# Start of the V projection: gain-column load, activation warm-up, first weight and x split, and matmul order for the first contraction block

A Trainium2 kernel in Tile, reviewed for correctness before it was run.

## The reference

~~~python
import jax, jax.numpy as jnp
from jax import lax
import numpy as np
D_MODEL = 1024
BATCH = 1
SEQ = 1024
DEPTH = 1
CHUNK = 64
D_MIX = D_MODEL
D_HGRN = D_MIX // 2
D_CONV = D_MIX - D_HGRN
HGRN_HEAD_DIM = 128
HGRN_HEADS = D_HGRN // HGRN_HEAD_DIM
CONV_WIDTH = 3
CONV_GROUPS = 8
EPS = 1e-6
IN_COLS = 4 * D_HGRN + 4 * D_CONV
kernel_name = "hgrn2_shortconv_parallel_hybrid"
def rmsnorm(x, g):
    xf = x.astype(jnp.float32)
    y = xf * lax.rsqrt(jnp.mean(xf * xf, axis=-1, keepdims=True) + EPS)
    return (y * g.astype(jnp.float32)).astype(x.dtype)
def grouped_rmsnorm(x, g, n_groups):
    bsz, s, w = x.shape
    xf = x.astype(jnp.float32).reshape(bsz, s, n_groups, w // n_groups)
    y = xf * lax.rsqrt(jnp.mean(xf * xf, axis=-1, keepdims=True) + EPS)
    return (y.reshape(bsz, s, w) * g.astype(jnp.float32)).astype(x.dtype)
def hgrn2_chunkwise(q, log_f, k, v):
    bsz, s, h, dk = q.shape
    dv = v.shape[-1]
    nc = s // CHUNK
    def split(t):
        return t.reshape(bsz, nc, CHUNK, h, t.shape[-1]).transpose(0, 3, 1, 2, 4)
    q, log_f, k, v = (split(t).astype(jnp.float32) for t in (q, log_f, k, v))
    b = jnp.cumsum(log_f, axis=3)
    g = b[..., -1:, :]
    q_dec = q * jnp.exp(b)
    k_inv = k * jnp.exp(-b)
    k_end = k * jnp.exp(g - b)
    causal = jnp.tril(jnp.ones((CHUNK, CHUNK), dtype=bool))
    scores = jnp.einsum('bhnck,bhnsk->bhncs', q_dec, k_inv)
    scores = jnp.where(causal, scores, 0.0)
    o_intra = jnp.einsum('bhncs,bhnsv->bhncv', scores, v)
    chunk_update = jnp.einsum('bhnsk,bhnsv->bhnkv', k_end, v)
    chunk_decay = jnp.exp(g[..., 0, :])
    def step(state, inp):
        dec, upd = inp
        return dec[..., None] * state + upd, state
    s0 = jnp.zeros((bsz, h, dk, dv), jnp.float32)
    _, s_before = lax.scan(step, s0, (jnp.moveaxis(chunk_decay, 2, 0),
                                      jnp.moveaxis(chunk_update, 2, 0)))
    s_before = jnp.moveaxis(s_before, 0, 2)
    o_inter = jnp.einsum('bhnck,bhnkv->bhncv', q_dec, s_before)
    o = o_intra + o_inter
    return o.transpose(0, 2, 3, 1, 4).reshape(bsz, s, h, dv)
def causal_depthwise_conv(u, w):
    c = u.shape[-1]
    return lax.conv_general_dilated(
        u, w.astype(u.dtype)[:, None, :], window_strides=(1,),
        padding=[(CONV_WIDTH - 1, 0)],
        dimension_numbers=('NWC', 'WIO', 'NWC'), feature_group_count=c)
def setup_inputs(seed: int = 0) -> dict:
    key = jax.random.key(seed)
    ks = jax.random.split(key, 9)
    f32 = jnp.float32
    x = jax.random.normal(ks[0], (BATCH, SEQ, D_MODEL), f32)
    norm_gain = 1.0 + 0.02 * jax.random.normal(ks[1], (DEPTH, D_MODEL), f32)
    w_in = jax.random.normal(ks[2], (DEPTH, D_MODEL, IN_COLS), f32) * D_MODEL ** -0.5
    lb_logits = 1.0 + 0.1 * jax.random.normal(ks[3], (DEPTH + 1, D_HGRN), f32)
    conv_w = jax.random.normal(ks[4], (DEPTH, CONV_WIDTH, D_CONV), f32) * CONV_WIDTH ** -0.5
    hgrn_norm_gain = 1.0 + 0.02 * jax.random.normal(ks[5], (DEPTH, D_HGRN), f32)
    conv_norm_gain = 1.0 + 0.02 * jax.random.normal(ks[6], (DEPTH, D_CONV), f32)
    w_out = jax.random.normal(ks[7], (DEPTH, D_MIX, D_MODEL), f32) * D_MIX ** -0.5
    final_norm_gain = 1.0 + 0.02 * jax.random.normal(ks[8], (D_MODEL,), f32)
    return {"x": x, "norm_gain": norm_gain, "w_in": w_in, "lb_logits": lb_logits,
            "conv_w": conv_w, "hgrn_norm_gain": hgrn_norm_gain,
            "conv_norm_gain": conv_norm_gain, "w_out": w_out,
            "final_norm_gain": final_norm_gain}
def reference(x, norm_gain, w_in, lb_logits, conv_w, hgrn_norm_gain,
              conv_norm_gain, w_out, final_norm_gain):
    bsz, s, _ = x.shape
    lower_bounds = jnp.cumsum(jax.nn.softmax(lb_logits.astype(jnp.float32), axis=0), axis=0)
    splits = [D_HGRN, 2 * D_HGRN, 3 * D_HGRN, 4 * D_HGRN,
              4 * D_HGRN + D_CONV, 4 * D_HGRN + 2 * D_CONV, 4 * D_HGRN + 3 * D_CONV]
    for l in range(DEPTH):
        h = rmsnorm(x, norm_gain[l])
        proj = jnp.einsum('bsd,dc->bsc', h, w_in[l])
        q, f_logit, i_in, z_a, u, gate_b, gate_c, z_b = jnp.split(proj, splits, axis=-1)
        lb = lower_bounds[l]
        f = lb + (1.0 - lb) * jax.nn.sigmoid(f_logit.astype(jnp.float32))
        log_f = jnp.log(f)
        k = 1.0 - f
        hs = (bsz, s, HGRN_HEADS, HGRN_HEAD_DIM)
        o_a = hgrn2_chunkwise(q.reshape(hs), log_f.reshape(hs), k.reshape(hs), i_in.reshape(hs))
        o_a = grouped_rmsnorm(o_a.reshape(bsz, s, D_HGRN).astype(x.dtype),
                              hgrn_norm_gain[l], HGRN_HEADS)
        o_a = o_a * jax.nn.silu(z_a)
        y_b = gate_b * causal_depthwise_conv(gate_c * u, conv_w[l])
        o_b = grouped_rmsnorm(y_b, conv_norm_gain[l], CONV_GROUPS) * jax.nn.silu(z_b)
        mixed = jnp.concatenate([o_a, o_b], axis=-1)
        x = x + jnp.einsum('bsc,cd->bsd', mixed, w_out[l])
    return rmsnorm(x, final_norm_gain)
_drawn_inputs = setup_inputs
def setup_inputs(seed=0):
    import zlib
    import numpy as np
    out = dict(_drawn_inputs(seed))
    spreads = {}
    factors = {}
    for name, (base, spread) in spreads.items():
        noise = np.random.default_rng([zlib.crc32(name.encode()), seed]).standard_normal(out[name].shape)
        drawn = base * np.exp(spread * noise) if base else spread * noise
        out[name] = __import__('jax').numpy.asarray(drawn.astype(out[name].dtype))
    for name, factor in factors.items():
        out[name] = (out[name] * factor).astype(out[name].dtype)
    return out
~~~

## The kernel before

This version passed the check below.

~~~python
import heapq
from contextlib import ExitStack
import concourse.bass as bass
import concourse.tile as tile
from concourse import mybir
from concourse.masks import make_identity
from concourse._compat import with_exitstack
F32 = mybir.dt.float32
F32R = mybir.dt.float32r
I32 = mybir.dt.int32
AF = mybir.ActivationFunctionType
ALU = mybir.AluOpType
PSUM = bass.MemoryType.PSUM
P = 128
D = 1024
S = 1024
NK = D // P
NT = S // P
W = 512
NH = 4
CH = 64
EPS = 1e-6
NWARM = 8
STEP = 16
SPACE = 7
LEAD = 5
NHL = 6
C_NG, C_HLB, C_CW, C_CG, C_HG = 0, 8, 16, 28, 32
NCOL = 36
A11, A12, A22, S1, S2, S3, S4 = range(7)
OPERAND = {"M1": (A11, "B11"), "M2": (A12, "B21"), "M3": (S4, "B22"), "M4": (A22, "T4"), "M5": (S1, "T1"),
           "M6": (S2, "T2"), "M7": (S3, "T3")}
ORDER = ["M1", "M5", "M2", "M6", "M3", "M4", "M7"]
NPLAIN = 2
PLAIN = ["P5", "P6", "P7", "P8", "P1", "P2", "P3", "P4"]
OPERAND.update({"P1": (A11, "B11"), "P2": (A12, "B21"), "P3": (A11, "B12"), "P4": (A12, "B22"), "P5": (S3, "B11"),
                "P6": (S4, "B21"), "P7": (S3, "B12"), "P8": (S4, "B22")})
class Stream:
    def __init__(self, nc):
        self.T, self.n, self.heap, self.work, self.seq, self.last = nc.tensor, 0, [], [], 0, 0
    def mm(self, *args, **kw):
        self.T.matmul(*args, **kw)
        self.n += 1
        self.due()
        if self.heap and self.heap[0][0] <= self.n and self.n >= self.last + SPACE:
            self.last = self.n
            heapq.heappop(self.heap)[2]()
            self.due()
    def due(self):
        while self.work and self.work[0][0] <= self.n:
            heapq.heappop(self.work)[2]()
    def later(self, delay, fn):
        heapq.heappush(self.heap, (self.n + delay, self.seq, fn))
        self.seq += 1
    def at(self, delay, *fns):
        for fn in fns:
            heapq.heappush(self.work, (self.n + delay, self.seq, fn))
            self.seq += 1
    def flush(self):
        while self.heap or self.work:
            q = min((q for q in (self.work, self.heap) if q), key=lambda q: q[0][0])
            self.n = max(self.n, q[0][0])
            heapq.heappop(q)[2]()
@with_exitstack
def hybrid_block(ctx: ExitStack, tc: tile.TileContext, xT, x, wv, wpair, wout, cols, fgain, out):
    nc = tc.nc
    A, V, G, T = nc.scalar, nc.vector, nc.gpsimd, nc.tensor
    hip = ctx.enter_context(tc.tile_pool(name="hip", bufs=NHL))
    lop = ctx.enter_context(tc.tile_pool(name="lop", bufs=NHL))
    rawp = ctx.enter_context(tc.tile_pool(name="rawp", bufs=6))
    tmp = ctx.enter_context(tc.tile_pool(name="tmp", bufs=8))
    qk = ctx.enter_context(tc.tile_pool(name="qk", bufs=2))
    const = ctx.enter_context(tc.tile_pool(name="const", bufs=1))
    sm = ctx.enter_context(tc.tile_pool(name="sm", bufs=2))
    dram = ctx.enter_context(tc.tile_pool(name="dram", bufs=2, space=bass.MemoryType.DRAM))
    psa = ctx.enter_context(tc.tile_pool(name="psa", bufs=1, space=PSUM))
    psb = ctx.enter_context(tc.tile_pool(name="psb", bufs=2, space=PSUM))
    pst = ctx.enter_context(tc.tile_pool(name="pst", bufs=2, space=PSUM))
    ctx.enter_context(tc.manual_schedule(engines={mybir.EngineType.PE, mybir.EngineType.SP, mybir.EngineType.Activation, mybir.EngineType.DVE, mybir.EngineType.Pool}))
    pe = Stream(nc)
    BUFS = {"tmp": 8, "keep": 3, "cn": 3}
    def t512(name, tag="tmp"):
        return tmp.tile([P, W], F32, tag=tag, name=name, bufs=BUFS[tag])
    def bank_a(i, name):
        return psa.tile([P, W], F32, tag=f"ps{i}", name=name)
    def f32(ap):
        return ap.bitcast(F32)
    XH = const.tile([P, 7, 4, W], F32R, name="XH")
    XL = const.tile([P, 7, 4, W], F32R, name="XL")
    vo = const.tile([P, NT, W], F32, name="vo")
    mb = const.tile([P, 4, S], F32, name="mb")
    ident = const.tile([P, P], F32, name="ident")
    mask = const.tile([P, P], F32, name="mask")
    NS = 3
    scbuf = [const.tile([P, P], F32, name=f"sc{i}") for i in range(NS)]
    rst = const.tile([P, NT], F32, name="rst")
    col = const.tile([P, NCOL], F32, name="col")
    epsc = const.tile([P, 1], F32, name="epsc")
    ones = const.tile([P, 1], F32, name="ones")
    zeros = const.tile([P, 1], F32, name="zeros")
    pa = [bank_a(t, f"pv{t}") for t in range(4)]
    V.memset(zeros, 0.0)
    V.memset(epsc, EPS)
    V.memset(ones, 1.0)
    mhalf = const.tile([P, NT], F32, name="mhalf")
    V.memset(mhalf, -0.5)
    for _ in range(NWARM):
        T.matmul(pa[3][:, :P], zeros.to_broadcast([P, P]), zeros.to_broadcast([P, P]), start=True, stop=True)
    make_identity(nc, ident)
    x0 = {}
    def x_at(hf, k):
        return x0[k] if hf == 0 else mb[:, k % 4, (k // 4) * W:(k // 4 + 1) * W]
    def v_parts(hf, k):
        b = ((S2, S1), (S3, S4))[hf][k // 4]
        return XH[:, b, k % 4, :], XL[:, b, k % 4, :]
    wvs = {}
    def split(hi, lo, src):
        A.copy(hi, src)
        V.tensor_tensor(lo, src, f32(hi), op=ALU.subtract)
    def load_wv(k):
        if k < 4:
            hi, lo = XH[:, A22, k, :], XL[:, A22, k, :]
        else:
            hi = hip.tile([P, W], F32R, tag="hi", name=f"wvh{k}")
            lo = lop.tile([P, W], F32R, tag="lo", name=f"wvl{k}")
        raw = rawp.tile([P, W], F32, tag="raw", name=f"wv{k}")
        nc.sync.dma_start(raw, wv[k])
        split(hi, lo, raw)
        wvs[k] = hi, lo
    V_ORDER = [range(NK), [4, 5, 6, 7, 0, 1, 2, 3]]
    def load_x(hf, k):
        if hf == 0:
            x0[k] = t512(f"x0_{k}")
        at = x_at(hf, k)
        hi, lo = v_parts(hf, k)
        g = col[:, C_NG + k:C_NG + k + 1]
        nc.sync.dma_start(at, xT[k, :, hf * W:(hf + 1) * W])
        if hf == 0 and k == 0:
            nc.sync.dma_start(col, cols)
        A.activation(hi, at, AF.Copy, scale=g)
        V.scalar_tensor_tensor(lo, at, g, f32(hi), op0=ALU.mult, op1=ALU.subtract)
    ssx = const.tile([P, 2, 4], F32, name="ssx")
    ssy = const.tile([P, 4], F32, name="ssy")
    def row_sum(t):
        xr = vo[:, 2 * t:2 * t + 2, :]
        nc.sync.dma_start(xr, x[t * P:(t + 1) * P, :].rearrange("p (a c) -> p a c", c=W))
        A.activation(xr, xr, AF.Square, accum_out=ssx[:, 0, t:t + 1])
    def half_row_sum(i):
        t, a = divmod(i, 2)
        xr = t512(f"xr{i}", "keep" if i < 3 else "cn") if i < 6 else qk.tile([P, W], F32, tag="kh", name=f"xr{i}")
        nc.sync.dma_start(xr, x[(4 + t) * P:(5 + t) * P, a * W:(a + 1) * W])
        A.activation(xr, xr, AF.Square, accum_out=(ssy if a else ssx[:, 1])[:, t:t + 1])
    def rsqrt(ap):
        G.tensor_tensor(ap, ap, mhalf[:, :ap.shape[1]], op=ALU.pow)
    def stats(hf):
        r = rst[:, 4 * hf:4 * hf + 4]
        if hf == 1:
            V.tensor_tensor(ssx[:, 1], ssx[:, 1], ssy, op=ALU.add)
        A.activation(r, ssx[:, hf], AF.Identity, bias=epsc, scale=1.0 / D)
        rsqrt(r)
    prs = {}
    def spread(hf):
        prs[hf] = pst.tile([P, W], F32, tag="t", name=f"pr{hf}")
        for t in range(4):
            T.transpose(prs[hf][:, t * P:(t + 1) * P], rst[:, 4 * hf + t:4 * hf + t + 1].to_broadcast([P, P]), ident)
    def normalise(hf, k):
        at = x_at(hf, k)
        V.scalar_tensor_tensor(at, at, col[:, C_NG + k:C_NG + k + 1], prs[hf], op0=ALU.mult, op1=ALU.mult)
    def split_a(b, k, fn=split):
        fn(XH[:, b, k, :], XL[:, b, k, :], x_at(*{A11: (0, k), A12: (0, k + 4), A22: (1, k + 4)}[b]))
    SUMS = {S3: ((0, 0), (0, 0), (1, 0), ALU.subtract), S1: ((1, 0), (1, 0), (1, 4), ALU.add),
            S2: ((1, 4), (1, 4), (0, 0), ALU.subtract), S4: ((0, 4), (0, 4), (1, 4), ALU.subtract)}
    def x_sum(which, k, eng):
        (h0, k0), (h1, k1), (h2, k2), op = SUMS[which]
        eng.tensor_tensor(x_at(h0, k + k0), x_at(h1, k + k1), x_at(h2, k + k2), op=op)
    def split_sum(which, k):
        h0, k0 = SUMS[which][0]
        split(XH[:, which, k, :], XL[:, which, k, :], x_at(h0, k + k0))
    def v_mms(hf, tiles, k):
        xh, xl = v_parts(hf, k)
        wh, wl = wvs[k]
        for t, p_ in enumerate(tiles):
            c = slice(t * P, (t + 1) * P)
            pe.mm(p_, xh[:, c], wh, start=(k == V_ORDER[hf][0]), stop=False)
            pe.mm(p_, xh[:, c], wl, start=False, stop=False)
            pe.mm(p_, xl[:, c], wh, start=False, stop=(k == V_ORDER[hf][-1]))
    def v_out(hf, t, p_):
        A.activation(vo[:, 4 * hf + t, :], p_, AF.Copy, scale=rst[:, 4 * hf + t:4 * hf + t + 1])
    G.memset(mask, 1.0)
    G.affine_select(out=mask, in_=mask, pattern=[[1, P]], compare_op=ALU.is_ge, fill=0.0, base=0,
                    channel_multiplier=-1)
    bones = const.tile([P, 2], F32, name="bones")
    G.memset(bones, 0.0)
    G.memset(bones[0:64, 0:1], 1.0 / 64)
    G.memset(bones[64:128, 1:2], 1.0 / 64)
    for s_ in scbuf:
        G.memset(s_, 0.0)
    pe.later(7 * 12 + 6, lambda: spread(0))
    for k in range(NK):
        load_wv(k)
        load_x(0, k)
        if 2 <= k < 6:
            row_sum(k - 2)
        if k == 6:
            stats(0)
        if k == NK - 1:
            load_x(1, V_ORDER[1][0])
            load_x(1, V_ORDER[1][1])
            half_row_sum(0)
            half_row_sum(1)
        v_mms(0, pa, k)
    lbt = const.tile([P, 4, NH], F32, name="lbt")
    l0, l1 = col[:, C_HLB:C_HLB + NH], col[:, C_HLB + NH:C_HLB + 2 * NH]
    V.tensor_tensor(lbt[:, 0], l0, l1, op=ALU.max)
    V.tensor_tensor(lbt[:, 1], l0, lbt[:, 0], op=ALU.subtract)
    V.tensor_tensor(lbt[:, 2], l1, lbt[:, 0], op=ALU.subtract)
    ex = const.tile([P, 2, NH], F32, name="ex")
    A.activation(ex, lbt[:, 1:3], AF.Exp)
    V.tensor_tensor(lbt[:, 3], ex[:, 0], ex[:, 1], op=ALU.add)
    V.reciprocal(lbt[:, 3], lbt[:, 3])
    lb = const.tile([P, NH], F32, name="lb")
    V.tensor_tensor(lb, ex[:, 0], lbt[:, 3], op=ALU.mult)
    oml = const.tile([P, NH], F32, name="oml")
    V.tensor_scalar(oml, lb, -1.0, 1.0, op0=ALU.mult, op1=ALU.add)
    npair = wpair.shape[0]
    products = [(n, m) for n in range(npair) for m in (PLAIN if n < NPLAIN else ORDER)]
    raws, sums, ops = {}, {}, {}
    prepared = {(0, name) for name in ("B11", "B21", "B12", "B22")}
    def fetch(n, *names):
        for name in names:
            raws.setdefault(n, {})[name] = rawp.tile([P, W], F32, tag="raw", name=f"{name}_{n}")
            nc.sync.dma_start(raws[n][name], wpair[n, ("B11", "B12", "B22", "B21").index(name)])
    def t_sum(n, name):
        b = raws[n]
        x, y = {"T1": ("B12", "B11"), "T2": ("B22", "T1"), "T3": ("B22", "B12"), "T4": ("B21", "T2")}[name]
        sums[n, name] = pst.tile([P, W], F32, tag="t", name=f"{name}_{n}")
        V.tensor_tensor(sums[n, name], b[x], b[y] if y in b else sums[n, y], op=ALU.subtract)
    def split_w(g):
        n, step = products[g]
        name = OPERAND[step][1]
        src = raws[n][name] if name in raws[n] else sums[n, name]
        hi = hip.tile([P, W], F32R, tag="hi", name=f"h{name}_{n}")
        lo = lop.tile([P, W], F32R, tag="lo", name=f"l{name}_{n}")
        A.copy(hi, src)
        pe.at(5, lambda: V.tensor_tensor(lo, src, f32(hi), op=ALU.subtract))
        ops[n, name] = hi, lo
    def prepare(g):
        if g >= len(products):
            return
        n, step = products[g]
        name = OPERAND[step][1]
        if (n, name) in prepared:
            return
        prepared.add((n, name))
        if name[0] == "T" and (n, name) not in sums:
            if name == "T4" and (n, "T2") not in sums:
                t_sum(n, "T2")
            t_sum(n, name)
        pe.at(14 if name[0] == "T" else 6, lambda: split_w(g))
        if n + 1 < npair and step in ("M6", "M7"):
            some = {"M6": ("B11", "B12", "B21"), "M7": ("B22",)}[step]
            pe.at(4, lambda: fetch(n + 1, *[b for b in some if b not in raws.get(n + 1, {})]))
    def product(ps, a, w, first, last=True, resumed=False):
        wh_, wl_ = w
        more = {} if not resumed else {"skip_group_check": True}
        for k in range(4):
            c = slice(k * P, (k + 1) * P)
            pe.mm(ps, wh_[:, c], XH[:, a, k, :], start=(first and k == 0), stop=False, **more)
            pe.mm(ps, wh_[:, c], XL[:, a, k, :], start=False, stop=False, **more)
            pe.mm(ps, wl_[:, c], XH[:, a, k, :], start=False, stop=(last and k == 3), **more)
    def bank_b(name):
        return psb.tile([P, W], F32, tag="ps", name=name)
    where = {}
    order = [2, 3, 0, 1]
    for n in range(NPLAIN, npair):
        where[n] = dict(zip("bdae", order))
        order = [order[2], order[1], order[3], order[0]]
    banks, kept = {}, {}
    def keep(name, n, ps):
        kept[n, name] = t512(f"{name}_{n}", "keep")
        A.copy(kept[n, name], ps)
    def run(g, handlers):
        n, step = products[g]
        c11, c12, c22, c21 = handlers
        if n < NPLAIN:
            i = int(step[1])
            if i % 2:
                banks[n, "p"] = bank_a({1: 0, 3: 1, 5: 2, 7: 3}[i], f"p{i}_{n}")
            ps = banks[n, "p"]
            prepare(g + LEAD)
            product(ps, OPERAND[step][0], ops[n, OPERAND[step][1]], i % 2 == 1, i % 2 == 0)
            if i % 2 == 0:
                {2: c11, 4: c12, 6: c21, 8: c22}[i](ps, None if i < 5 else rs1)
            return
        key = {"M1": "b", "M2": "a", "M3": "d", "M4": "e", "M5": "d", "M6": "b", "M7": "b"}[step]
        first = step in ("M1", "M2", "M4", "M5")
        if first:
            i = where[n][key]
            banks[n, key] = bank_a(i, f"p{key}_{n}")
        ps = banks[n, key]
        prepare(g + LEAD)
        product(ps, OPERAND[step][0], ops.pop((n, OPERAND[step][1])), first, resumed=not first)
        if step in ("M1", "M4", "M5", "M6"):
            keep({"M1": "m1", "M4": "m4", "M5": "m5", "M6": "u2"}[step], n, ps)
        elif step == "M2":
            c11(ps, kept.pop((n, "m1")))
        elif step == "M3":
            c12(ps, kept.pop((n, "u2")))
        else:
            c22(ps, kept.pop((n, "m5")))
            c21(ps, kept.pop((n, "m4")))
    def add(out_, ps, t):
        if t is None:
            A.copy(out_, ps)
        else:
            V.tensor_tensor(out_, ps, t, op=ALU.mult if t is rs1 else ALU.add)
    def head(h):
        gates = [None, None]
        gts = sm.tile([P, NT, 2], F32, tag="gt", name=f"gt{h}")
        qhs, khs = [None, None], {}
        lbc, omc = lb[:, h:h + 1], oml[:, h:h + 1]
        def forget(hf):
            lag = (24, 128)[hf] if h == 0 else 0
            def on(ps, t):
                nm = f"{h}_{hf}"
                if not (h == 0 and khs):
                    for i in (0, 1) if h == 0 else (hf,):
                        khs[i] = qk.tile([P, W], F32, tag="kh", name=f"kh{h}_{i}")
                f = khs[hf]
                add(f, ps, t)
                pe.at(lag + 4, lambda: A.activation(f, f, AF.Sigmoid),
                      lambda: A.activation(f, f, AF.Identity, scale=omc, bias=lbc))
                pe.at(lag + 20, lambda: decays(f, nm))
            def decays(kh, nm):
                e = t512(f"e{nm}")
                ev = e.rearrange("p (a b c) -> p a b c", b=2, c=CH)
                khv = kh.rearrange("p (a b c) -> p a b c", b=2, c=CH)
                gt = gts[:, 4 * hf:4 * hf + 4]
                gates[hf] = kh, e
                def scan(c0):
                    V.tensor_tensor_scan(e[:, c0:c0 + CH], kh[:, c0:c0 + CH], zeros.to_broadcast([P, CH]), 1.0,
                                         op0=ALU.mult, op1=ALU.add)
                for i in range(8):
                    pe.at(i, lambda i=i: scan(i * CH))
                pe.at(16, lambda: A.copy(gt, ev[:, :, :, CH - 1]),
                      lambda: A.activation(kh, kh, AF.Identity, scale=-1.0, bias=ones))
                def inverse():
                    ei = t512(f"ei{nm}")
                    eis.append(ei)
                    eis.append(ei.rearrange("p (a b c) -> p a b c", b=2, c=CH))
                eis = []
                gap = (5, 9)[hf]
                pe.at(9, inverse)
                for i in range(4):
                    pe.at(9 + gap * i, lambda c0=i * P: V.reciprocal(eis[0][:, c0:c0 + P], e[:, c0:c0 + P]))
                pe.at(10 + 4 * gap - 3, lambda: G.tensor_tensor(kh, kh, eis[0], op=ALU.mult),
                      lambda: G.tensor_tensor(ev[:, :, 0, :], ev[:, :, 0, :],
                                              eis[1][:, :, 0, CH - 1:CH].to_broadcast([P, 4, CH]), op=ALU.mult),
                      lambda: G.tensor_tensor(khv[:, :, 0, :], khv[:, :, 0, :],
                                              gt[:, :, 0:1].to_broadcast([P, 4, CH]), op=ALU.mult))
            return on
        def query(hf):
            lag = (62, 182)[hf] if h == 0 else (38, 78)[hf]
            def on(ps, t):
                if qhs[hf] is None:
                    for i in (0, 1) if h == 0 else (hf,):
                        qhs[i] = qk.tile([P, W], F32, tag="qh", name=f"qh{h}_{i}")
                add(qhs[hf], ps, t)
                pe.at(lag, lambda: V.tensor_tensor(qhs[hf], qhs[hf], gates[hf][1], op=ALU.mult))
            return on
        gg = sm.tile([P, NT - 1], F32, tag="gg", name=f"gg{h}")
        kts, states, decayed = {}, {}, {}
        def scores(pr):
            hf, a = divmod(pr, 4)
            n_ = f"{h}_{pr}"
            kp, qp = gates[hf][0][:, a * P:(a + 1) * P], qhs[hf][:, a * P:(a + 1) * P]
            psc = psb.tile([P, 2, P], F32, tag="ps", name=f"psc{n_}")
            T.matmul(psc[:, 0], kp, qp, start=True, stop=True)
            T.transpose(psc[:, 1], kp, ident)
            kts[pr] = sm.tile([P, P], F32, tag="kt", name=f"kt{n_}", bufs=3)
            pe.at(2, lambda: A.copy(kts[pr], psc[:, 1]),
                  lambda: V.copy_predicated(scbuf[(h * NT + pr) % NS], mask.bitcast(I32), psc[:, 0]))
        def combine(pr):
            hf, a = divmod(pr, 4)
            n_ = f"{h}_{pr}"
            qp = qhs[hf][:, a * P:(a + 1) * P]
            vp = vo[:, pr, h * P:(h + 1) * P]
            sc, state = scbuf[(h * NT + pr) % NS], states.get(pr)
            po = psb.tile([P, 2, P], F32, tag="ps", name=f"po{n_}")
            if pr < NT - 1:
                T.matmul(po[:, 1], kts[pr], vp, start=True, stop=True)
            if state is not None:
                T.matmul(po[:, 0], qp, state, start=True, stop=False)
            T.matmul(po[:, 0], sc, vp, start=(state is None), stop=True)
            def after():
                if pr == 0:
                    V.tensor_tensor(gg[:, 0:3], gts[:, 0:3, 1], gts[:, 1:4, 0], op=ALU.mult)
                if pr == 2:
                    V.tensor_tensor(gg[:, 3:], gts[:, 3:NT - 1, 1], gts[:, 4:NT, 0], op=ALU.mult)
                if pr < NT - 1:
                    st = sm.tile([P, P], F32, tag="state", name=f"st{n_}")
                    g = gg[:, pr:pr + 1]
                    if state is None:
                        V.tensor_scalar(st, po[:, 1], g, None, op0=ALU.mult)
                    else:
                        V.scalar_tensor_tensor(st, po[:, 1], g, decayed[pr], op0=ALU.mult, op1=ALU.add)
                    states[pr + 1] = st
                A.copy(vp, po[:, 0])
                A.activation(po[:, 0], po[:, 0], AF.Square, accum_out=ssa[:, h, pr:pr + 1])
            def decay():
                decayed[pr + 1] = sm.tile([P, P], F32, tag="dec", name=f"dec{n_}")
                A.activation(decayed[pr + 1], states[pr + 1], AF.Copy, scale=gg[:, pr + 1:pr + 2])
            pe.at(2, after)
            if pr < NT - 1:
                if pr < NT - 2:
                    pe.at(6, decay)
                    pe.later(STEP // 2, lambda: scores(pr + 2))
                pe.later(STEP, lambda: combine(pr + 1))
            else:
                pe.at(8, lambda: head_norm(h))
        def start():
            pe.later(0, lambda: scores(0))
            pe.later(8, lambda: scores(1))
            pe.later(STEP + 4, lambda: combine(0))
        return (forget(0), query(0), query(1), forget(1)), start
    ssa = const.tile([P, NH, NT], F32, name="ssa")
    def head_norm(h):
        s = ssa[:, h, :]
        A.activation(s, s, AF.Identity, bias=epsc, scale=1.0 / P)
        pe.at(3, lambda: rsqrt(s))
        def scale(hf):
            ov = vo[:, 4 * hf:4 * hf + 4, h * P:(h + 1) * P]
            G.tensor_tensor(ov, ov, s[:, 4 * hf:4 * hf + 4].unsqueeze(2).to_broadcast([P, 4, P]), op=ALU.mult)
        pe.at(8, lambda: scale(0))
        pe.at(16, lambda: scale(1))
    def conv_y(j, hf):
        return mb[:, j, hf * W:(hf + 1) * W]
    def conv_in(j):
        cw = [col[:, C_CW + 3 * j + i:C_CW + 3 * j + i + 1] for i in range(3)]
        us = [None, None]
        cs = [None, None]
        def tap(hf, i):
            y, cu = conv_y(j, hf), us[hf]
            V.scalar_tensor_tensor(y[:, i:], cu[:, :W - i], cw[2 - i], y[:, i:], op0=ALU.mult, op1=ALU.add)
            if hf == 1:
                V.scalar_tensor_tensor(y[:, :i], us[0][:, W - i:], cw[2 - i], y[:, :i], op0=ALU.mult, op1=ALU.add)
        def mult(hf):
            V.tensor_tensor(us[hf], us[hf], cs[hf], op=ALU.mult)
        def conv(hf):
            A.activation(conv_y(j, hf), us[hf], AF.Copy, scale=cw[2])
            pe.at(7, lambda: tap(hf, 1))
            pe.at(13, lambda: tap(hf, 2))
        def on_u(hf):
            def on(ps, t):
                us[hf] = t512(f"us{j}_{hf}", "tmp" if j else "cn")
                add(us[hf], ps, t)
                if hf == 1 and j:
                    pe.at(3, lambda: mult(1))
                    pe.at(7, lambda: conv(1))
            return on
        def on_c(hf):
            def on(ps, t):
                cs[hf] = t512(f"c{j}_{hf}", "tmp" if j else "keep")
                add(cs[hf], ps, t)
                if hf == 0 or j == 0:
                    pe.at(3, lambda: mult(hf))
                if hf == 0:
                    pe.at(7 if j else 90, lambda: conv(0))
                    if j == 0:
                        pe.at(100, lambda: conv(1))
            return on
        return on_u(0), on_c(0), on_c(1), on_u(1)
    def conv_out(j):
        cg = col[:, C_CG + j:C_CG + j + 1]
        def norm(hf, sq):
            nm = f"{j}_{hf}"
            pss = psb.tile([P, 2, 4], F32, tag="ps", name=f"pss{nm}")
            for t in range(4):
                T.matmul(pss[:, :, t], sq[:, t * P:(t + 1) * P], bones, start=True, stop=True)
            r2 = sm.tile([P, 2, 4], F32, tag="r2", name=f"r2{nm}")
            pe.at(3, lambda: A.activation(r2, pss, AF.Identity, bias=epsc, scale=1.0))
            pe.at(10, lambda: rsqrt(r2.rearrange("p g t -> p (g t)")))
            def to_rows():
                prr = psb.tile([2 * 4, P], F32, tag="ps", name=f"prr{nm}")
                T.transpose(prr, r2.rearrange("p g t -> p (g t)"), ident)
                rr = sm.tile([2 * 4, P], F32, tag="rr", name=f"rr{nm}", bufs=1)
                pe.at(2, lambda: A.copy(rr, prr))
                pe.at(9, lambda: store(rr))
            def store(rr):
                rows = dram.tile([2 * 4, P], F32, tag="rows", name=f"rows{nm}")
                nc.sync.dma_start(rows, rr)
                pe.at(22, lambda: load(rows))
            def load(rows):
                rs2 = t512(f"rs2{nm}", "cn")
                for g in range(2):
                    nc.sync.dma_start(rs2[g * 64:(g + 1) * 64, :],
                                      rows[g * 4:(g + 1) * 4].rearrange("t p -> (t p)").partition_broadcast(64))
                pe.at(28, lambda: scale(rs2))
            def scale(rs2):
                y = conv_y(j, hf)
                V.scalar_tensor_tensor(y, y, cg, rs2, op0=ALU.mult, op1=ALU.mult)
            pe.later(28, to_rows)
        def on_b(hf):
            def on(ps, t):
                y = conv_y(j, hf)
                b = t512(f"b{j}_{hf}", "cn")
                add(b, ps, t)
                pe.at(4, lambda: V.tensor_tensor(y, y, b, op=ALU.mult))
                pe.at(14, lambda: A.activation(b, y, AF.Square))
                pe.later(60 if j == 0 else 44, lambda: norm(hf, b))
            return on
        def on_z(hf):
            def on(ps, t):
                y = conv_y(j, hf)
                z, sg = t512(f"z{j}_{hf}"), t512(f"sg{j}_{hf}")
                add(z, ps, t)
                pe.at(9, lambda: A.activation(sg, z, AF.Sigmoid))
                pe.at(14, lambda: G.tensor_tensor(z, z, sg, op=ALU.mult))
                pe.at(20, lambda: G.tensor_tensor(y, y, z, op=ALU.mult))
            return on
        return on_b(0), on_z(0), on_z(1), on_b(1)
    place = {4: (A11, 0), 5: (A11, 2), 6: (A12, 0), 7: (A12, 2), 0: (S2, 0), 1: (S2, 2), 2: (S1, 0), 3: (S1, 2)}
    def mixed(part, k, hf):
        b, u = place[k]
        return part[:, b, u + hf, :]
    def put(k, hf, src):
        hi = mixed(XH, k, hf)
        A.copy(hi, src)
        pe.at(4, lambda: V.tensor_tensor(mixed(XL, k, hf), src, f32(hi), op=ALU.subtract))
    gated = {}
    def gate_a(i):
        def on(j, hf):
            def on_(ps, t):
                z = t512(f"za{j}_{hf}")
                sg = qk.tile([P, W], F32, tag="kh", name=f"sga{j}_{hf}")
                add(z, ps, t)
                pe.at(4, lambda: A.activation(sg, z, AF.Sigmoid))
                pe.at(10, lambda: G.tensor_tensor(z, z, sg, op=ALU.mult))
                gated[j, hf] = z
                def channels():
                    pt = bank_b(f"pt{j}_{hf}")
                    for t_ in range(4):
                        T.transpose(pt[:, t_ * P:(t_ + 1) * P], vo[:, 4 * hf + t_, j * P:(j + 1) * P], ident)
                    pe.at(3, lambda: V.scalar_tensor_tensor(z, pt, col[:, C_HG + j:C_HG + j + 1], z, op0=ALU.mult,
                                                            op1=ALU.mult))
                pe.later(28 if i == 0 else 38, channels)
            return on_
        return on(2 * i, 0), on(2 * i + 1, 0), on(2 * i + 1, 1), on(2 * i, 1)
    tiles = [bank_b("pv4"), bank_b("pv5"), bank_a(0, "pv6"), bank_a(1, "pv7")]
    rs1 = t512("rs1", "keep")
    pe.later(62, lambda: spread(1))
    pe.at(66, lambda: A.copy(rs1, prs[1]))
    first = ("B11", "B21", "B12", "B22")
    L = lambda k: lambda: load_x(1, k)
    N = lambda hf, *ks: [lambda k=k: normalise(hf, k) for k in ks]
    B = lambda b, *ks: [lambda k=k: split_a(b, k) for k in ks]
    X = lambda s, *ks: [lambda k=k: x_sum(s, k, V) for k in ks]
    XS = lambda s, *ks: [lambda k=k: split_sum(s, k) for k in ks]
    O = lambda hf, *ts: [lambda t=t: v_out(hf, t, (pa, tiles)[hf][t]) for t in ts]
    H = lambda *js: [lambda i=i: half_row_sum(i) for i in js]
    SW = lambda g: [lambda: split_w(g)]
    work = {
        0: O(0, 0, 1) + N(0, 0) + [L(6)] + O(0, 2) + N(0, 1) + O(0, 3) + H(2, 3) + N(0, 2),
        1: [L(7)] + N(0, 3, 4) + H(4, 5) + N(0, 5) + B(A11, 0),
        2: [L(0), lambda: fetch(0, *first)] + H(6, 7) + N(0, 6, 7) + B(A11, 1),
        3: [L(1)] + B(A11, 2, 3) + [lambda: stats(1)] + B(A12, 0),
        4: [L(2)] + SW(0) + B(A12, 1, 2),
        5: [L(3)] + SW(1) + B(A12, 3),
        6: N(1, 0, 4) + SW(2),
        7: N(1, 1, 5) + SW(3),
        8: O(1, 0, 1) + N(1, 2, 6) + [lambda: fetch(1, *first)] + O(1, 2, 3),
        9: N(1, 3, 7),
        10: X(S3, 0, 1),
        11: X(S3, 2, 3),
        12: X(S1, 0, 1) + B(A22, 0),
        13: X(S1, 2, 3) + B(A22, 1),
        14: B(A22, 2, 3) + XS(S1, 0),
        15: XS(S1, 1, 2),
        16: XS(S1, 3) + X(S2, 0),
        17: X(S2, 1, 2, 3) + [lambda: fetch(2, "B11", "B12", "B22", "B21")],
        18: XS(S2, 0, 1) + X(S4, 0),
        19: XS(S2, 2, 3) + X(S4, 1),
        20: XS(S3, 0, 1) + X(S4, 2),
        21: XS(S3, 2, 3) + X(S4, 3),
        22: XS(S4, 0, 1),
        23: XS(S4, 2),
        24: XS(S4, 3),
    }
    for i, todo in work.items():
        for j, fn in enumerate(todo):
            pe.at(12 * i + j * 10 // len(todo), fn)
    for k in V_ORDER[1]:
        v_mms(1, tiles, k)
    wo = {}
    OUT_ORDER = [4, 5, 6, 7, 0, 1, 2, 3]
    def load_out(n, k):
        i = OUT_ORDER.index(k)
        if n == 1:
            hi, lo = [part[:, (S3, A22)[i // 4], i % 4, :] for part in (XH, XL)]
        elif i >= NHL:
            hi, lo = [part[:, S4, i - NHL, :] for part in (XH, XL)]
        else:
            hi = hip.tile([P, W], F32R, tag="hi", name=f"woh{k}")
            lo = lop.tile([P, W], F32R, tag="lo", name=f"wol{k}")
        raw = rawp.tile([P, W], F32, tag="raw", name=f"wo{n}_{k}")
        nc.sync.dma_start(raw, wout[n, k])
        wo[n, k] = hi, lo
        def go():
            A.copy(hi, raw)
            pe.at(3, lambda: V.tensor_tensor(lo, raw, f32(hi), op=ALU.subtract))
        return go
    tasks = []
    for h in range(NH):
        tasks += [(conv_in(h), None), head(h), (conv_out(h), None)]
    tasks += [(gate_a(0), None), (gate_a(1), None)]
    for g, (n, step) in enumerate(products):
        if n == npair - 1:
            i = ORDER.index(step)
            if i == 1:
                for k in (4, 5):
                    put(k, 0, conv_y(k - 4, 0))
            if i == 3:
                put(6, 0, conv_y(2, 0))
            if i == 5:
                put(7, 0, conv_y(3, 0))
            if i == 4:
                for k in (0, 1):
                    pe.at(4 + 4 * k, lambda k=k: put(k, 0, gated[k, 0]))
            if i == 6:
                pe.at(10, lambda: pe.at(10, lambda: put(2, 0, gated[2, 0])))
            for k in {2: [0], 3: [1], 4: [2], 5: [3, 6], 6: [4, 7]}.get(i, ()):
                pe.at(16, load_out(0, OUT_ORDER[k]))
        run(g, tasks[n][0])
        if step == "M7" and n % 3 == 1 and n < 3 * NH:
            pe.at(62, tasks[n][1])
        if n == 1 and step == "P4":
            pe.at(108, tasks[1][1])
    ssr = const.tile([P, 2, NT], F32, name="ssr")
    rf = const.tile([P, NT], F32, name="rf")
    groups = [[0, 1]] + [[t] for t in range(2, NT)]
    jobs = [(0, g) for g in groups] + [(1, [t]) for t in range(NT)]
    xres, r0, r1 = {}, {}, {}
    ssl = const.tile([P, 1], F32, name="ssl")
    def out_mms(ps, slots, n, ks, c0=0, c1=W):
        for k in ks:
            hi, lo = wo[n, k]
            wh, wl = hi[:, c0:c1], lo[:, c0:c1]
            for p_, t in zip(ps, slots):
                p_ = p_[:, c0:c1]
                c = slice(t % 4 * P, (t % 4 + 1) * P)
                xh, xl = mixed(XH, k, t // 4)[:, c], mixed(XL, k, t // 4)[:, c]
                pe.mm(p_, xh, wh, start=(k == OUT_ORDER[0]), stop=False)
                pe.mm(p_, xh, wl, start=False, stop=False)
                pe.mm(p_, xl, wh, start=False, stop=(k == OUT_ORDER[-1]))
    def residual(i):
        if i < len(jobs):
            n, g = jobs[i]
            for t in g:
                xres[n, t] = t512(f"xo{n}_{t}")
                nc.sync.dma_start(xres[n, t], x[t * P:(t + 1) * P, n * W:(n + 1) * W])
    pe.at(14, load_out(0, OUT_ORDER[5]))
    residual(0)
    residual(1)
    gf = [qk.tile([P, W], F32, tag="qh", name=f"gf{n}") for n in range(2)]
    for n in range(2):
        nc.sync.dma_start(gf[n], fgain[n * W:(n + 1) * W].partition_broadcast(P))
    pe.at(30, lambda: put(3, 0, gated[3, 0]))
    for i, k in enumerate((4, 5, 6, 7)):
        pe.at(20 + 6 * i, lambda k=k: put(k, 1, conv_y(k - 4, 1)))
    for i, k in enumerate((0, 1, 3, 2)):
        pe.at(44 + 6 * i, lambda k=k: put(k, 1, gated[k, 1]))
    for i in range(NK):
        pe.at(80 + 12 * i, lambda k=OUT_ORDER[i]: load_out(1, k)())
    free = list(order)
    for i, (n, g) in enumerate(jobs):
        last = i == len(jobs) - 1
        for c0, c1 in [(0, W // 2), (W // 2, W)] if last else [(0, W)]:
            ps = []
            for t in g:
                ps.append(bank_a(free[0], f"po{n}_{t}_{c0}"))
                free.append(free.pop(0))
            out_mms(ps, g, n, OUT_ORDER, c0, c1)
            for t, po in zip(g, ps):
                xr = xres[n, t]
                if c0 == 0:
                    if n == 0:
                        r0[t] = vo[:, t, :]
                    else:
                        r1[t] = t512(f"r1_{t}")
                r = (r0 if n == 0 else r1)[t][:, c0:c1]
                V.tensor_tensor(r, po[:, c0:c1], xr[:, c0:c1], op=ALU.add)
                A.activation(xr[:, c0:c1], r, AF.Square, accum_out=ssr[:, n, t:t + 1] if c0 == 0 else ssl)
                if n == 0:
                    G.tensor_tensor(r, r, gf[0], op=ALU.mult)
                elif last and c0 == 0:
                    V.tensor_tensor(r, r, gf[1][:, c0:c1], op=ALU.mult)
        residual(i + 2)
        if n == 0:
            continue
        t = g[0]
        rc, ot = rf[:, t:t + 1], out[t * P:(t + 1) * P, :]
        y0, y1 = t512(f"y0_{t}", "keep"), t512(f"y1_{t}", "keep")
        V.tensor_tensor(rc, ssr[:, 0, t:t + 1], ssr[:, 1, t:t + 1], op=ALU.add)
        if last:
            V.tensor_scalar(rc, rc, 1.0 / D, EPS, op0=ALU.mult, op1=ALU.add)
            A.activation(rc, ssl, AF.Sqrt, bias=rc, scale=1.0 / D)
            V.tensor_tensor(r, r, gf[1][:, c0:c1], op=ALU.mult)
            V.reciprocal(rc, rc)
            V.tensor_scalar(y0, r0[t], rc, None, op0=ALU.mult)
            nc.sync.dma_start(ot[:, :W], y0)
            A.activation(y1[:, :W // 2], r1[t][:, :W // 2], AF.Copy, scale=rc)
            V.tensor_scalar(y1[:, W // 2:], r1[t][:, W // 2:], rc, None, op0=ALU.mult)
            nc.sync.dma_start(ot[:, W:], y1)
        else:
            A.activation(rc, rc, AF.Sqrt, bias=epsc, scale=1.0 / D)
            V.reciprocal(rc, rc)
            V.scalar_tensor_tensor(y1, r1[t], rc, gf[1], op0=ALU.mult, op1=ALU.mult)
            A.activation(y0, r0[t], AF.Copy, scale=rc)
            nc.sync.dma_start(ot[:, :W], y0)
            nc.sync.dma_start(ot[:, W:], y1)
    pe.flush()
_OUT_SHAPE = (1, S, D)
def _pack(inputs):
    import numpy as np
    x = np.asarray(inputs["x"])[0]
    w = np.asarray(inputs["w_in"])[0]
    wo = np.asarray(inputs["w_out"])[0]
    def blocks(c0, c1):
        def one(half, c):
            return w[half * W:(half + 1) * W, c:c + P].reshape(4, P, P).transpose(1, 0, 2).reshape(P, W)
        return np.stack([one(0, c0), one(0, c1), one(1, c1), one(1, c0)])
    pairs = []
    for h in range(NH):
        pairs.append((4 * W + h * P, 6 * W + h * P))
        pairs.append((W + h * P, h * P))
        pairs.append((5 * W + h * P, 7 * W + h * P))
    pairs += [(3 * W, 3 * W + P), (3 * W + 2 * P, 3 * W + 3 * P)]
    lb = np.asarray(inputs["lb_logits"]).reshape(2, NH, P).transpose(2, 0, 1).reshape(P, 2 * NH)
    cw = np.asarray(inputs["conv_w"])[0].reshape(3, 4, P).transpose(2, 1, 0).reshape(P, 12)
    ng = np.asarray(inputs["norm_gain"])[0].reshape(NK, P).T
    cg = np.asarray(inputs["conv_norm_gain"])[0].reshape(4, P).T
    hg = np.asarray(inputs["hgrn_norm_gain"])[0].reshape(4, P).T
    c = np.ascontiguousarray
    return {
        "xT": c(x.T.reshape(NK, P, S)),
        "x": c(x),
        "wv": c(w[:, 2 * W:3 * W].reshape(NK, P, W)),
        "wpair": c(np.stack([blocks(*p) for p in pairs])),
        "wout": c(np.stack([wo[:, :W].reshape(NK, P, W), wo[:, W:].reshape(NK, P, W)])),
        "cols": c(np.concatenate([ng, lb, cw, cg, hg], axis=1)),
        "fgain": c(np.asarray(inputs["final_norm_gain"])),
    }
def kernel(**inputs):
    import concourse.bacc as bacc
    from concourse.bass_utils import run_bass_kernel_spmd
    arrays = _pack(inputs)
    nc = bacc.Bacc("TRN2", target_bir_lowering=False, num_devices=1, dynamic_dma_scratch_size=256)
    args = [nc.dram_tensor(k, a.shape, mybir.dt.from_np(a.dtype), kind="ExternalInput").ap()
            for k, a in arrays.items()]
    out = nc.dram_tensor("out", (S, D), F32, kind="ExternalOutput").ap()
    with tile.TileContext(nc, schedule_with_timeline_sim=True) as tc:
        hybrid_block(tc, *args, out)
    r = run_bass_kernel_spmd(nc, [arrays], core_ids=[0])
    return r.results[0]["out"].reshape(_OUT_SHAPE)
~~~

## The change

The change shortens the time before the first real matmul. The gain columns load from the ACT queue while SP starts on x, a one-column copy makes ScalarE do its start-up work early, and the first weight block is rounded on VectorE while ScalarE rounds the first x block. The first block's matmuls run term by term over the four banks, so TensorE can start with the two high parts before either low part exists. One more warm-up matmul covers the remaining wait.

~~~diff
--- before.py
+++ after.py
@@ -19,9 +19,9 @@
 W = 512
 NH = 4
 CH = 64
 EPS = 1e-6
-NWARM = 8
+NWARM = 9
 STEP = 16
 SPACE = 7
 LEAD = 5
 NHL = 6
@@ -98,11 +98,13 @@
     epsc = const.tile([P, 1], F32, name="epsc")
     ones = const.tile([P, 1], F32, name="ones")
     zeros = const.tile([P, 1], F32, name="zeros")
     pa = [bank_a(t, f"pv{t}") for t in range(4)]
+    nc.scalar.dma_start(col, cols)
     V.memset(zeros, 0.0)
     V.memset(epsc, EPS)
     V.memset(ones, 1.0)
+    A.copy(rst[:, :1], zeros)
     mhalf = const.tile([P, NT], F32, name="mhalf")
     V.memset(mhalf, -0.5)
     for _ in range(NWARM):
         T.matmul(pa[3][:, :P], zeros.to_broadcast([P, P]), zeros.to_broadcast([P, P]), start=True, stop=True)
@@ -124,21 +126,26 @@
             hi = hip.tile([P, W], F32R, tag="hi", name=f"wvh{k}")
             lo = lop.tile([P, W], F32R, tag="lo", name=f"wvl{k}")
         raw = rawp.tile([P, W], F32, tag="raw", name=f"wv{k}")
         nc.sync.dma_start(raw, wv[k])
-        split(hi, lo, raw)
+        if k == 0:
+            V.tensor_copy(hi, raw)
+            firsts.append(lambda: V.tensor_tensor(lo, raw, f32(hi), op=ALU.subtract))
+        else:
+            split(hi, lo, raw)
         wvs[k] = hi, lo
+    firsts = []
     V_ORDER = [range(NK), [4, 5, 6, 7, 0, 1, 2, 3]]
     def load_x(hf, k):
         if hf == 0:
             x0[k] = t512(f"x0_{k}")
         at = x_at(hf, k)
         hi, lo = v_parts(hf, k)
         g = col[:, C_NG + k:C_NG + k + 1]
         nc.sync.dma_start(at, xT[k, :, hf * W:(hf + 1) * W])
+        A.activation(hi, at, AF.Copy, scale=g)
         if hf == 0 and k == 0:
-            nc.sync.dma_start(col, cols)
-        A.activation(hi, at, AF.Copy, scale=g)
+            load_wv(0)
         V.scalar_tensor_tensor(lo, at, g, f32(hi), op0=ALU.mult, op1=ALU.subtract)
     ssx = const.tile([P, 2, 4], F32, name="ssx")
     ssy = const.tile([P, 4], F32, name="ssy")
     def row_sum(t):
@@ -178,13 +185,15 @@
         split(XH[:, which, k, :], XL[:, which, k, :], x_at(h0, k + k0))
     def v_mms(hf, tiles, k):
         xh, xl = v_parts(hf, k)
         wh, wl = wvs[k]
-        for t, p_ in enumerate(tiles):
-            c = slice(t * P, (t + 1) * P)
-            pe.mm(p_, xh[:, c], wh, start=(k == V_ORDER[hf][0]), stop=False)
-            pe.mm(p_, xh[:, c], wl, start=False, stop=False)
-            pe.mm(p_, xl[:, c], wh, start=False, stop=(k == V_ORDER[hf][-1]))
+        some = [[(xh, wh)], [(xl, wh)], [(xh, wl)]] if (hf, k) == (0, 0) else [[(xh, wh), (xh, wl), (xl, wh)]]
+        for terms in some:
+            for t, p_ in enumerate(tiles):
+                c = slice(t * P, (t + 1) * P)
+                for a, b in terms:
+                    pe.mm(p_, a[:, c], b, start=(k == V_ORDER[hf][0] and a is xh and b is wh),
+                          stop=(k == V_ORDER[hf][-1] and a is xl))
     def v_out(hf, t, p_):
         A.activation(vo[:, 4 * hf + t, :], p_, AF.Copy, scale=rst[:, 4 * hf + t:4 * hf + t + 1])
     G.memset(mask, 1.0)
     G.affine_select(out=mask, in_=mask, pattern=[[1, P]], compare_op=ALU.is_ge, fill=0.0, base=0,
@@ -196,10 +205,13 @@
     for s_ in scbuf:
         G.memset(s_, 0.0)
     pe.later(7 * 12 + 6, lambda: spread(0))
     for k in range(NK):
-        load_wv(k)
+        if k:
+            load_wv(k)
         load_x(0, k)
+        if k == 0:
+            firsts[0]()
         if 2 <= k < 6:
             row_sum(k - 2)
         if k == 6:
             stats(0)
~~~

## The check

The check is the build for the chip, then a run in the instruction-level simulator with its race detector on. The run must end, and the outputs must be finite and agree with the reference within bounds. The ways it can end:

A. it passes
B. a data race: two accesses to the same memory (SBUF, PSUM or DRAM) that nothing orders, a PSUM bank conflict among them
C. a semaphore race: a wait that different increments can meet, or an increment or clear that is not ordered with a wait and can change what the wait sees
D. deadlock or hang: instructions wait on each other for ever, whether the build finds the cycle, the simulator stops, or the run times out
E. NaN or inf turns up in an output or on the way
F. wrong values: finite, but they differ from the reference by more than the check allows
G. a read of memory that was never written or still holds another tile's data, or an access out of bounds
H. the build refuses the kernel: no space, an operand or instruction that the hardware rules do not allow, or a check of the builder such as low-precision accumulation
I. the chip stops the program with an error

## The review, before the run

The five engines are listed in `tc.manual_schedule`, so each one runs in the order written. The question is whether the new order still gives every read a prior write.

**Order through the first block.** SP now issues `x0_0`, then `wv0`. ACT issues `col`, runs `A.copy(rst[:, :1], zeros)`, then `A.activation(hi, at, AF.Copy, scale=g)`. DVE runs its memsets, `V.tensor_copy(hi, raw)`, the x `scalar_tensor_tensor`, then `firsts[0]()`. PE needs xh (ACT) and wh (DVE), then xl (DVE), then wl (DVE). PE's term order xh·wh, xl·wh, xh·wl matches the DVE order. No engine waits on something queued behind its own later work, so there is no cycle.

**Closures and names.** `firsts = []` is bound before any call of `load_wv`. The lambda captures `hi`, `lo` and `raw` of that one call. `load_x` keeps its own `hi` and `lo`, so the nested `load_wv(0)` does not disturb its later `V.scalar_tensor_tensor(lo, ...)`. `if k: load_wv(k)` avoids a second load, and `wvs[0]` is set before `v_mms(0, pa, 0)`. The half-1 call for k=0 does not meet `hf == 0 and k == 0`.

**PSUM groups.** Each `pa[t]` is 512 fp32, one full bank. At (0,0), start is true only for `a is xh and b is wh`, once per bank, and this is the first real matmul in that bank. The eight following matmuls, two per bank, have start false. Stop needs k=7 in half 0 or k=3 in half 1, with `a is xl`; that is the third term there, as before. In half 1, start falls on k=4, first term only. Groups open in four banks at once existed already between k trips. The PSUM page's rule that a first matmul clears its whole bank is respected, because no two groups share one. The extra warm-up writes only `pa[3]`, before that bank's real start.

**Stream counts.** (0,0) still issues 12 `pe.mm` calls, so every `pe.at` and `pe.later` offset keeps its meaning.

**`col`.** It is written once, and the write is traced before all readers, among them the ACT scale, the DVE scalar and the later `lbt` work. Tile makes each reader wait. This is the only DMA issued from ACT. If its completion semaphore is one of a shared set of eight, a ninth DMA such as `wv3` on SP could share it. The DMA page warns that two in-flight transfers on one semaphore can satisfy each other's wait. Tile generates these semaphores and tracks the DMA processors, and no manual semaphore is involved. This place deserves the least trust, since the earlier kernel issued DMAs only from SP.

**`rst`.** The warm-up copy writes column 0 from `zeros`, after its memset. `stats(0)` then overwrites columns 0 to 3 on the same engine before `rsqrt` or `spread` reads them. No reader sees the dummy value.

**`XH[:, A22, 0]`.** DVE writes it, PE reads it in both halves, and `split_a(A22, 0)` overwrites it around matmul 144 of half 1. The last use, k=0 in half 1, is matmuls 48 to 59. Tile also tracks the overlap.

**Slots.** `raw` tiles are first written in the order wv0, wv1 and so on, and `x0_k` also in order. `raw` of wv0 is released by two DVE reads, and its slot is reused six tiles later. There are no new tiles and no extra space.

**Numerics and dtypes.** `hi` is F32R, so `V.tensor_copy` has to round as `A.copy` did. DVE already produces F32R matmul operands for every `lo`. The residual is taken from the stored `hi`, so a different tie rule would be absorbed by `lo`. If the copy did not round, one of eight blocks in half 0 would lose its correction; no line suggests that. Swapping two terms only changes the order of fp32 sums.

**DVE operands.** All start at partition 0, so no quadrant mismatch arises.

Chances: A 0.90, B 0.02, C 0.02, D 0.015, E 0.005, F 0.015, G 0.005, H 0.015, I 0.005.

Forecast: A

## The result

The version passed the check. It also gave the right result on a Trainium2 chip.

## Which parts matter

Each of these was run through the same check:

- the change without its part at lines 102 to 102 (from `V.memset(zeros, 0.0)`) of the kernel before: was refused by the build ("  line 772, in kernel: with tile.TileContext(nc, schedule_with_timeline_sim=True) as tc:")
- the change without its part at lines 138 to 140 (from `if hf == 0 and k == 0:`) of the kernel before: was refused by the build ("IndexError: list index out of range /   line 774, in kernel: hybrid_block(tc, *args, out) /   line 213, in hybrid_block: firsts[0]()")
- the change without its part at lines 182 to 202 (from `for t, p_ in enumerate(tiles):`) of the kernel before: read memory that it had not written, or went out of bounds ("RuntimeError: Attempt to read data for sbuf tensor XL_90 (id: 7) accessed memory that's uninitialized")

## Why

The change moves three things: the load of `col`, the load and split of weight block 0, and the order of the first twelve matmuls. All three moves fit together, and the whole passed in the simulator and on the chip.

**The gain columns.** The old `nc.sync.dma_start(col, cols)` inside `load_x` is gone, so `nc.scalar.dma_start(col, cols)` is the only writer of `col`. It stands before every reader in code order, among them `A.activation(hi, at, AF.Copy, scale=g)`, the DVE `scalar_tensor_tensor` and the `lbt` work. Tile makes each reader wait for that write. With this line left out, the build refused the kernel. The text shown names only the `with tile.TileContext(...)` line, so a `col` without a writer is the likely cause, but the message does not state it.

**Weight block 0.** The loop now says `if k: load_wv(k)`, so `load_wv(0)` is called only from `load_x`. With the `load_x` part left out, nothing filled `firsts`, and `firsts[0]()` raised "IndexError: list index out of range".

**The deferred low part.** For k = 0, `lo` is `XL[:, A22, 0, :]`, and only the lambda in `firsts` writes it before the V matmuls read it. The loop runs `firsts[0]()` after `load_x(0, k)` and before `v_mms(0, pa, k)`. The run without lines 182 to 202 lost that call, the new matmul order and the `if k:` guard, so block 0 was also loaded twice. It read uninitialised bytes of `XL_90`, which is what an uncalled lambda leaves behind. Calling `firsts[0]()` after `v_mms` should fail in the same way (not run).

**Engine order.** DVE runs `V.tensor_copy(hi, raw)`, then the low part of x, then the low part of the weight. PE takes (xh, wh), then (xl, wh), then (xh, wl). Each term needs only data that DVE and ACT reach without waiting for PE, so no cycle forms.

**Accumulation flags.** At (0, 0), `start` requires `a is xh and b is wh`, so each of the four banks gets one start and two adding matmuls. If the flag were left as `k == V_ORDER[hf][0]` alone, the second and third terms would on the chip each overwrite the sum (not run). `stop` requires the last k and `a is xl`, which is the third term there, as before. The last term at (0, 0) is (xh, wl), but k = 0 is not the last block, so no group is left unclosed. The twelve `pe.mm` calls remain twelve, so the offsets in `pe.at` and `pe.later` do not shift.

**The warm-up copy.** `A.copy(rst[:, :1], zeros)` follows the memset of `zeros`, and `stats(0)` overwrites columns 0 to 3 on the same engine before any reader.

**Not settled.** No run isolates the term order, the ninth warm-up matmul, the warm-up copy or the move of the first rounding to VectorE. They are shown to work only as part of the whole. That the change makes the start faster is not shown either.

## On a chip

The chip run gave the right result, so what the simulator could leave open is closed for that run. The page "PSUM — Partial Sum Buffer" of the Trainium skill says that the written-bits persist from one kernel to the next; the code does not depend on them, because each bank's first real matmul carries the start flag. Whether rounding to F32R on VectorE gives the same bits as on ScalarE is not shown; the right result does not need equal bits, because the low part is taken from the stored `hi`.

## The review in hindsight

The forecast was right. The deciding step was to follow the three parts of the split edit together: `firsts` is bound before use, "`if k: load_wv(k)` avoids a second load", and the DVE order of low parts matches the PE order of terms. Two of the runs with parts left out break where `firsts` is not filled or not called; no run tests whether the order of terms matters. The reading of the start and stop flags was also worked out per bank, and no run isolates it.

Two details are inaccurate without changing the result. The review says that an unrounded copy would hurt "one of eight blocks in half 0". The same `wvs[0]` is read again by `v_mms(1, tiles, 0)`, so the damage would reach both halves.

It also places `split_a(A22, 0)` "around matmul 144 of half 1". The V matmuls of half 1 number only 8 × 12 = 96. Entry 12 of `work` has three items with this one last, so its offset is 144 + 20 // 3 = 150 from that start, and it falls among the later products. The conclusion that the last read of the block, at matmuls 48 to 59, comes earlier still holds.

The doubt about a shared DMA semaphore was a fair place to look. It was closed by Tile's ownership of semaphores, and the passing check agrees.

## What to carry to other kernels

When a load or a deferred write is moved, check that exactly one call remains for each buffer and that it stands before the first reader in code order. The runs with a part left out show a refused build, an index error and a read of unwritten memory when one side of such a pair is missing. When the terms of an accumulation are reordered, count the start flags per PSUM bank: only the first matmul of the group may carry one, because a start clears the written-bits of the whole bank in the quadrants it writes.
